# A change to a kernel

A Trainium2 kernel in raw Bass. Each change is traced through the code before it is run; then its result is given, and at the end why.

## The inputs

From the reference program:

~~~python
D_MODEL = 1024
BATCH = 1
SEQ = 256
DEPTH = 2
N_A = DEPTH // 2
N_B = DEPTH - N_A
HEAD_DIM = 64
CHUNK = 128
N_SG = 12
SG_WIDTH = N_SG * HEAD_DIM
DIL_PAIRS = ((128, 1), (512, 4), (2048, 16))
HEADS_PER_DIL = 4
N_DIL_HEADS = HEADS_PER_DIL * len(DIL_PAIRS)
DIL_Q_WIDTH = N_DIL_HEADS * HEAD_DIM
DIL_OUT_WIDTH = HEADS_PER_DIL * HEAD_DIM
N_MEM = 256
MEM_HEADS = 4
MEM_WIDTH = MEM_HEADS * HEAD_DIM
N_EXPERTS = 16
N_EXPERT_GROUPS = 4
EXPERTS_PER_GROUP = N_EXPERTS // N_EXPERT_GROUPS
TOP_K = 2
D_EXPERT = 1024
MOE_BLOCK = 128
ALPHA = (2 * DEPTH) ** 0.25
BETA = (8 * DEPTH) ** -0.25
LN_EPS = 1e-5
ATT_SCALE = 1.0 / math.sqrt(HEAD_DIM)
RET_HEADS = 8
RET_DK = 64
RET_DV = 128
RET_CHUNK = 128
RET_THETA = 10000.0
DSA_HEADS = 8
DSA_DIM = 64
ROT_DIM = DSA_DIM // 4
ROPE_THETA = 500000.0
IDX_HEADS = 4
IDX_DIM = 64
TOPK_MAX = 256
Q_BLOCK = 128
RWKV_HEADS = 8
RWKV_DIM = 64
DECAY_LORA = 64
AAA_LORA = 64
GATE_LORA = 128
RWKV_GN_EPS = 64e-5
D_FF = 2816
RMS_EPS = 1e-6
def setup_inputs(seed=0):
    out = dict(first_inputs(seed))
    for name, value in second_inputs(seed + 1).items():
        if name != "x":
            out[name + "_2"] = value
    return out
def setup_inputs(seed=0):
    import zlib
    import numpy as np
    out = dict(_drawn_inputs(seed))
    spreads = {}
    factors = {'sg_ln_g': 7.659,
     'sg_ln_b': 3.231,
     'norm_ffa_2': 2.7,
     'rwkv_w2_2': 8.0,
     'rwkv_a0_2': 2.848,
     'rwkv_k_k_2': 26.378,
     'rwkv_k_a_2': 5.21,
     'rwkv_ln_w_2': 16.819,
     'rwkv_ln_b_2': 23.986,
     'norm_ffb_2': 4.198,
     'norm_final_2': 22.842}
    for name, (base, spread) in spreads.items():
        noise = np.random.default_rng([zlib.crc32(name.encode()), seed]).standard_normal(out[name].shape)
        drawn = base * np.exp(spread * noise) if base else spread * noise
        out[name] = __import__('jax').numpy.asarray(drawn.astype(out[name].dtype))
    for name, factor in factors.items():
        out[name] = (out[name] * factor).astype(out[name].dtype)
    return out
~~~

## The kernel

This version passes the check below. Parts that the changes do not touch are left out, as marked.

~~~python
from contextlib import ExitStack
import math
import numpy as np
import concourse.bass as bass
from concourse import mybir
F32 = mybir.dt.float32
F32R = mybir.dt.float32r
I32 = mybir.dt.int32
ALU = mybir.AluOpType
ACT = mybir.ActivationFunctionType
AX = mybir.AxisListType
P = 128
D = 1024
KC = D // P
SEQ = 256
T = SEQ // P
LAYERS = 2
HD = 64
SG = 768
N_SG = SG // HD
# ... lines 21 to 28 left out
RH, RDV = 8, 128
# ... lines 30 to 34 left out
CH = 64
ALPHA = (2 * LAYERS) ** 0.25
LN_EPS, RMS_EPS, GN_EPS = 1e-5, 1e-6, 64e-5
SCALE = 1.0 / math.sqrt(HD)
# ... lines 39 to 41 left out
DECAY = math.exp(-0.5)
# ... lines 43 to 46 left out
BANKS = 4
# ... lines 48 to 77 left out
def constants():
# ... lines 79 to 82 left out
    one["ident"] = np.eye(P, dtype=f)
    one["before"] = (s < t).astype(f)
    one["ones"] = np.ones((P, P), f)
    one["zeros"] = np.zeros((P, P), f)
    one["iota"] = np.broadcast_to(np.arange(CAP, dtype=f) + 1, (P, CAP))
    one["causal_qp"] = (s <= t).astype(f)
    q = (i[:, None, None] + P * np.arange(T)[None, :, None])
    k = np.arange(SEQ)[None, None, :]
    one["reldist"] = (k - q).astype(f).reshape(P, -1)
    for d in DILATIONS:
        ok = (k <= q) & ((q - k) % d == 0) & ((q - k) // d <= DIL_WINDOW)
# ... lines 94 to 103 stand in the diff
    m = 1
    while m < CH:
        lv.append(((sc // (2 * m) == tc // (2 * m)) & (sc % (2 * m) < m) & (tc % (2 * m) >= m)).astype(f))
        m *= 2
    two["levels"] = np.concatenate(lv, 1)
    two["ident_chunk"] = (sc == tc).astype(f)
    two["ones"] = np.ones((P, P), f)
    two["headsum"] = ((s // HD) == (t // HD)).astype(f)
    gam = np.log(1.0 - 2.0 ** (-5.0 - np.arange(RH, dtype=np.float64)))
    rel = np.arange(SEQ)[None, None, :] - i[:, None, None]
    dec = np.where(rel >= 0, np.exp(gam[None, :, None] * np.maximum(rel, 0)), 0.0) * HD ** -0.5
    two["decay"] = dec.astype(f).reshape(P, -1)
# ... lines 116 to 139 left out
    def next(self, k=1):
        self.n += k
        return self.value(self.n)
# ... lines 143 to 147 left out
    def take(self):
        place, turn = self.n % self.size, self.n // self.size
        self.n += 1
        return place, turn
# ... lines 152 to 154 left out
def build(nc, a, out, regions=("A", "moe0", "B", "moe1", "two"), layers_two=LAYERS):
    (c1_at, _), (c2_at, _) = constants()
    NC = max(max(v[1] for v in c1_at.values()), max(v[1] for v in c2_at.values()))
    with ExitStack() as ctx:
        def sb(name, shape, dt=F32):
            return ctx.enter_context(nc.sbuf_tensor(name, shape, dt))
# ... lines 161 to 169 left out
        XT, XH = sb_twice("x_chan", [P, KC, SEQ])
        H, H_parts = sb_twice("h_tok", [P, T, D])
        GB = sb("norm_gain_bias", [P, 2, D])
        C = sb("tables", [P, NC + 512])
        ARENA = 21760
        W, W_parts = sb_twice("arena", [P, ARENA])
        ps = ctx.enter_context(nc.psum_tensor("psum", [P, 8, 512], F32))
# ... lines 177 to 194 left out
        def tab(at, name, *shape):
            lo, hi = at[name]
            v = C[:, lo:hi]
            if shape:
                v = v.rearrange("p (a b) -> p a b", b=shape[-1])
            return v
        ident = tab(c1_at, "ident")
# ... lines 202 to 210 left out
        SEMS = {r: stage_semaphores("_" + r, slots) for r, slots in RING_OF.items()}
        s_full, s_free, s_slot, s_acc_full, s_acc_free, s_used, s_v2p, s_a2p, s_v2a, s_a2v = SEMS["A"]
        def use(semaphores):
            nonlocal s_full, s_free, s_slot, s_acc_full, s_acc_free, s_used, s_v2p, s_a2p, s_v2a, s_a2v
            s_full, s_free, s_slot, s_acc_full, s_acc_free, s_used, s_v2p, s_a2p, s_v2a, s_a2v = semaphores
# ... lines 216 to 223 left out
        s_factors = sem("dilated_factors_known")
        s_room = sem("arena_free_for_experts")
# ... lines 226 to 232 stand in the diff
            def __init__(self, eng, name):
                self.e, self.name = eng, name
                self.jobs, self.pieces = Ring(RING_OF["A"]), Ring(BANKS)
                self.next_high, self.in_high = 0, {}
                self.c = {k: Counter(s) for k, s in
                          (("acc", s_acc_full), ("accf", s_acc_free), ("v2p", s_v2p), ("a2p", s_a2p),
                           ("v2a", s_v2a), ("a2v", s_a2v), ("nb", s_nb), ("aj", s_aj),
                           ("hi", s_hi), ("split", s_split),
                           ("gates", s_gates), ("half", s_half), ("x", s_x), ("root", s_root_known), ("exp", s_exp))}
                for k, s in s_load.items():
# ... lines 243 to 302 left out
            def skip(self, k=1):
                self.pieces.n += k
            def take(self):
                return self.pieces.take()[0]
            def filled(self):
                return self.pieces.value((self.pieces.n - 1) // BANKS + 1)
            def emptied(self):
                return self.pieces.value((self.pieces.n - 1) // BANKS + 1)
            def read_out(self, n):
                return self.pieces.value(n // BANKS + 2)
        class Tensor(Engine):
            def pad(self):
                while self.pieces.n % BANKS:
                    b = self.take()
                    self.e.wait_ge(s_free[b], self.emptied())
                    self.e.nop().then_inc(s_full[b], 1)
                while self.jobs.n % self.jobs.size:
                    self.jobs.take()
            def mm(self, *args, **kw):
                return nc.tensor.matmul(*args, **kw)
            def transposes(self, blocks):
                b = self.take()
                self.e.wait_ge(s_free[b], self.emptied())
                for lo, src, rows, cols in blocks:
                    last = nc.tensor.transpose(ps[0:cols, b, lo:lo + rows], src, ident[0:rows, 0:rows])
                last.then_inc(s_full[b], 1)
                return b
# ... lines 330 to 413 left out
        class Lanes(Engine):
            def other_jobs(self, k):
                self.jobs.n += k
            def sync(self):
                self.e.drain()
            def pad(self, owner=False):
                while self.pieces.n % BANKS:
                    if owner:
                        b = self.take()
                        self.e.wait_ge(s_full[b], self.filled())
                        self.e.nop().then_inc(s_free[b], 1)
# ... lines 425 to 430 left out
        def tiny(*shape):
            size = int(np.prod(shape))
            lo = tiny_at[0]
            tiny_at[0] += size
            assert tiny_at[0] <= 1200
            r = small[:, lo:lo + size]
            if len(shape) == 2:
                r = r.rearrange("p (a b) -> p a b", b=shape[1])
            elif len(shape) == 3:
                r = r.rearrange("p (a b c) -> p a b c", b=shape[1], c=shape[2])
            return r
        lay = Layout()
# ... lines 443 to 448 left out
        CAT_L, X_L, MEM_H, MEM_L = (view(lo, KC, SEQ, of=W_parts) for lo in (3584, 5632, 0, 7680))
        special = lay.at
        UG, SGW, SWT = lay(T, 2 * SG), lay(N_SG, P), lay(N_SG, P)
        lay = Layout(special)
        QT, KT, VV = lay(6, SEQ), lay(6, SEQ), lay(T, SG)
        SBUFF, BIAS = lay(2, T, SEQ), lay(2, T, SEQ)
        lay = Layout(after_mem)
# ... lines 456 to 465 left out
        def of_table(lo):
            return C[:, lo:lo + 2 * D].rearrange("p (k n) -> p k n", n=D)
# ... lines 468 to 471 left out
        LSUM, MX, NMX, RCP = (tiny(DIL_HEADS, T) for _ in range(4))
        ST, MVAR, RSTD = tiny(T, 12, 6)[:, :, 0:4, :], tiny(T, 2), tiny(T)
# ... lines 474 to 481 stand in the diff
        WR_FLAT = WR.rearrange("p k n -> p (k n)")
        LOGIT_PARTS = sb("logit_parts", [P, SEQ])
        BR = tiny(EXPERTS)
        LG, PR, SEL, E01, GATES, POS, PSEL = (tiny(T, EXPERTS) for _ in range(7))
        GSUM, PAIR, TOP_GROUP = tiny(T, 12), tiny(T, 4), tiny(T, 8)
        GATHER_COLS = tiny(LAYERS * 2, KC)
        WORK, WORK2, TOP = tiny(T, 24), tiny(T, 24), tiny(T, 8)
        CNT = tiny(8)
        POS2, GT2 = tiny(T, 2), tiny(T, 2)
        LSE, LW = tiny(DIL_HEADS, T), tiny(DIL_HEADS, T)
        LM, LS4 = tiny(DIL_OUT, T), tiny(DIL_OUT, T)
        NPASS = sb("n_passes", [1, 1], I32)
# ... lines 494 to 510 left out
        pe, v, s, g, sp = (Tensor(nc.tensor, "pe"), Lanes(nc.vector, "v"), Lanes(nc.scalar, "s"),
                           Relay(nc.gpsimd, "g"), Stream(nc.sync, "sp"))
# ... lines 513 to 515 left out
        def copy_channels(en, mine, dst, n_chunks, gain=None, bias=None):
            for i, c in enumerate(range(0, n_chunks, 2)):
# ... lines 518 to 523 left out
                for j in range(m):
                    src, o = ps[:, b, j * SEQ:(j + 1) * SEQ], dst[:, c + j, :]
                    if gain is not None:
# ... lines 527 to 529 left out
                        else:
                            last = nc.scalar.activation(o, src, ACT.Identity, scale=gain[:, c + j:c + j + 1],
                                                        bias=bias[:, c + j:c + j + 1])
# ... lines 533 to 544 left out
        def pe_turn_tokens(src=H, ready=None, between=None, ahead=0, turns=0):
# ... lines 546 to 548 left out
            banks = [pe.take() for _ in range(KC // 2)]
# ... lines 550 to 565 left out
        def chunk_ready(entry, k):
            if k % 2 == 0:
                pe.e.wait_ge(s_free[(entry + k // 2) % BANKS], pe.read_out(entry + k // 2))
# ... lines 569 to 578 left out
        def v_scores(heads, probs, bias=None, settle=True):
# ... lines 580 to 601 left out
        def s_scores(heads, probs, bias=False):
            for h in heads:
                if bias:
# ... lines 605 to 607 left out
                    for t in range(T):
                        last = nc.scalar.activation(probs[:, h, t, :], BUF["scores"][:, i, t, :], ACT.Exp,
                                                    bias=NMX[:, h, t:t + 1], accum_out=LSUM[:, h, t:t + 1])
                    last.then_inc(s_a2v, 1)
                else:
# ... lines 613 to 615 left out
                    for t in range(T):
                        last = nc.scalar.activation(probs[:, h, t, :], ps[:, b, t * SEQ:(t + 1) * SEQ], ACT.Exp,
                                                    bias=NMX[:, h, t:t + 1], scale=SCALE,
# ... lines 619 to 706 left out
        def s_load_gb(gain, bias, n, wait=True):
# ... lines 708 to 722 left out
        def copy_piece(en, dst):
            b = en.take()
            en.e.wait_ge(s_full[b], en.filled())
            if en is s:
                nc.scalar.activation(dst, heads2(b), ACT.Copy).then_inc(s_free[b], 1)
            else:
                nc.vector.tensor_copy(dst, heads2(b)).then_inc(s_free[b], 1)
        def v_take_acc(dst):
            v.e.wait_ge(s_acc_full, v.c["acc"].next())
            nc.vector.tensor_copy(dst, ps[:, 4, :].rearrange("p (c n) -> p c n", n=SEQ)).then_inc(s_acc_free, 1)
# ... lines 733 to 758 left out
        def v_add_experts(l, between=None):
# ... lines 760 to 770 left out
            for t in range(T):
# ... lines 772 to 777 left out
                nc.vector.bn_aggr(MVAR[:, t, :], ST[:, t, 0:2, :]).then_inc(s_v2a, 1)
# ... lines 779 to 785 left out
        def pe_a():
            pe.e.wait_ge(s_load["ident"], 16)
            pe_keep_busy(9)
            pe.e.wait_ge(s_load["mem"], 16)
            pe.to_channels(H, KC)
            mem, x = (MEM_H, MEM_L), (XH, X_L)
            pe_chan(mem, 0)
            pe.e.wait_ge(s_load["x"], 16)
# ... lines 794 to 797 left out
            pe.e.wait_ge(s_free[done % BANKS], pe.read_out(done))
            for i in range(2 * SG // BLK):
# ... lines 800 to 804 left out
                if i == 1:
                    pe.e.wait_ge(s_load["sgw"], 32)
                    for i4 in range(2):
# ... lines 808 to 815 stand in the diff
            pe.e.wait_ge(s_v2p, pe.c["v2p"].next())
            for i in range(3):
# ... lines 818 to 825 left out
            pe.e.wait_ge(s_free[(q_piece) % BANKS], pe.read_out(q_piece))
# ... lines 827 to 849 left out
            for n in (pe.pieces.n - 2, pe.pieces.n - 1):
                pe.e.wait_ge(s_free[n % BANKS], pe.read_out(n))
        def s_a():
            s.e.dma_start(C[:, 0:P], a["tables1"][:, 0:P]).then_inc(s_load["ident"], 16)
# ... lines 854 to 883 left out
            for i in range(LAYERS):
                for j, x in enumerate((a["ln1_g"], a["ln1_b"])):
                    s.e.dma_start(GATHER_COLS[:, 2 * i + j, :].rearrange("p (j k) -> p j k", k=2),
                                  x[i].rearrange("(j q k) -> q j k", q=P, k=2)).then_inc(s_load["route_bias_cols"], 16)
# ... lines 888 to 891 left out
        def v_a():
# ... lines 893 to 905 left out
            v.e.wait_ge(s_load["tables1"], 16)
            def masked(i):
                b = v.take()
                v.e.wait_ge(s_full[b], v.filled())
                for j in range(4):
                    last = nc.vector.tensor_tensor(SWT[:, i * 4 + j, :], ps[:, b, j * P:(j + 1) * P],
                                                   tab(c1_at, "causal_qp"), ALU.mult)
# ... lines 913 to 916 left out
            v.skip()
            masked(2)
# ... lines 919 to 925 stand in the diff
            v.e.wait_ge(s_load["gb"], 32)
            v_norm(UG[:, :, SG:2 * SG], SG, LN_EPS, GB[:, 0, 0:SG], GB[:, 1, 0:SG])[-1].then_inc(s_v2p, 1)
# ... lines 928 to 946 left out
            nc.vector.nop().then_inc(s_v2p, 1)
# ... lines 948 to 974 left out
        def sp_a():
            sp.blocks(a["w_mem_k"][0], 0, MEM_W)
            sp.e.dma_start(H[:, :, :], a["mem"].rearrange("(t p) n -> p t n", p=P)).then_inc(s_load["mem"], 16)
            sp.blocks(a["w_mem_v"][0], 0, MEM_W)
            sp.e.dma_start(X[:, :, :], a["x"].rearrange("(t p) n -> p t n", p=P)).then_inc(s_load["x"], 16)
            sp.blocks(a["w_in_a"], 0, (RAW - 2) * BLK)
            sp.e.dma_start(C[:, P:a["tables1"].shape[1]], a["tables1"][:, P:]).then_inc(s_load["tables1"], 16)
            sp.e.dma_start(SGW[:, :, :], a["sg_w"].rearrange("g p q -> p g q")).then_inc(s_load["sgw"], 16)
            sp.e.dma_start(SGBR[:, :], a["sg_b"]).then_inc(s_load["sgw"], 16)
            sp.e.dma_start(WR[:, :, :], a["w_router"].rearrange("(k p) n -> p k n", p=P)).then_inc(s_load["router"], 16)
            sp.e.dma_start(BR[:, :], a["b_router"].partition_broadcast(P)).then_inc(s_load["route_bias_cols"], 16)
# ... lines 986 to 991 stand in the diff
            sp.blocks(a["w_out_a"], 0, D)
        slopes = [float(2.0 ** (-8.0 * (h + 1) / DIL_HEADS)) for h in range(DIL_HEADS)]
# ... lines 994 to 996 left out
        def pe_score_pair(p, q, k):
            banks = []
            for _ in range(2):
                banks.append(pe.take())
                pe.e.wait_ge(s_free[banks[-1]], pe.emptied())
            for t in range(T):
                for i, h in enumerate((2 * p, 2 * p + 1)):
                    last = pe.mm(ps[:, banks[i], t * SEQ:(t + 1) * SEQ], q(h)[:, t * P:(t + 1) * P], k(h),
                                 start=True, stop=True)
                    if t == T - 1:
                        last.then_inc(s_full[banks[i]], 1)
# ... lines 1008 to 1012 left out
        def pe_value_pair(p, turned, out, val, probs):
            for n in turned:
                pe.e.wait_ge(s_free[n % BANKS], pe.read_out(n))
# ... lines 1016 to 1019 left out
        def pe_b():
# ... lines 1021 to 1028 left out
            pe.e.wait_ge(s_free[q_piece % BANKS], pe.read_out(q_piece))
# ... lines 1030 to 1035 left out
            for n in k_pieces:
                pe.e.wait_ge(s_free[n % BANKS], pe.read_out(n))
            def score(p):
                pe_score_pair(p, lambda h: QT[rows_of(h), h // 2, :], lambda h: KT[rows_of(h), h // 2, :])
            def values(p, turned):
                if p % 2 == 0:
                    done = v_pieces[p // 2]
                    pe.e.wait_ge(s_free[done % BANKS], pe.read_out(done))
# ... lines 1044 to 1059 left out
            def memory_values(heads, pieces):
                for h, n in zip(heads, pieces):
                    pe.e.wait_ge(s_free[n % BANKS], pe.read_out(n))
# ... lines 1063 to 1119 left out
        def s_b():
# ... lines 1121 to 1124 left out
            gain, bias = norm_col("ln2_g", 0), norm_col("ln2_b", 0)
            for c in range(0, KC, 2):
                b = s.take()
                s.e.wait_ge(s_full[b], s.filled())
                for j in range(2):
                    last = nc.scalar.activation(XH[:, c + j, :], ps[:, b, j * SEQ:(j + 1) * SEQ], ACT.Identity,
                                                scale=gain[:, c + j:c + j + 1], bias=bias[:, c + j:c + j + 1])
# ... lines 1132 to 1191 left out
        def v_b():
# ... lines 1193 to 1196 left out
            gain, bias = norm_col("ln2_g", 0), norm_col("ln2_b", 0)
# ... lines 1198 to 1279 left out
            sums = [LSE[:, d * 4:(d + 1) * 4, :] for d in range(3)]
# ... lines 1281 to 1354 left out
        def pe_moe(l):
# ... lines 1356 to 1404 left out
            def step(j, opened, act, spares=(None, None)):
                rows = []
# ... lines 1407 to 1425 left out
            def half_step(half, opened):
                rows = []
# ... lines 1428 to 1512 left out
        def s_moe(l):
# ... lines 1514 to 1546 left out
            for k in range(4):
                gain, bias = (GATHER_COLS[:, 2 * l + x, k:k + 1] for x in range(2))
                last = nc.scalar.activation(XG[:, k, :], ps[:, b, k * P:(k + 1) * P], ACT.Identity,
                                            scale=gain, bias=bias)
# ... lines 1551 to 1560 left out
        def v_moe(l):
# ... lines 1562 to 1717 left out
            for k in range(4):
                gain, bias = (GATHER_COLS[:, 2 * l + x, 4 + k:5 + k] for x in range(2))
# ... lines 1720 to 1863 left out
        PV = tiny(PV_N)
        PV_BOTH = tiny(LAYERS * PV_STEP)
        OMMU, OMKA = tiny(RW_CHUNKS), tiny(4)
# ... lines 1867 to 1873 stand in the diff
        lay = Layout()
        AH, AL, XL = (lay(n, SEQ, of=W_parts) for n in (D_FF // P, D_FF // P, KC))
        FSIL, FTMP, RATE = lay(2, SEQ), lay(2, SEQ), lay(SEQ)
        HALF_RATE = tiny(T)
        HIGH = [ring_parts[:, RAW + i, :] for i in range(HIGHS)] + [H_parts.rearrange("p t n -> p (t n)")]
        lay = Layout()
# ... lines 1880 to 1883 left out
        RVT, RGT, QKT, STM, RO = lay(T, D), lay(T, D), lay(KC, SEQ), lay(4, 384), lay(T, D)
# ... lines 1885 to 1887 left out
        lay = Layout(branch)
        DCT = lay(KC, SEQ)
        IS, RL, WORKD, MASK = lay(T, SEQ), lay(T, SEQ), lay(T, SEQ), lay(T, SEQ)
        DPRB, DSB, DPTR = lay(DH, T, SEQ), lay(2, T, SEQ), lay(4, T, SEQ)
# ... lines 1892 to 1899 stand in the diff
        NGT = VCM.rearrange("p a b -> p (a b)").rearrange("p (t n) -> p t n", t=T)
# ... lines 1901 to 1907 stand in the diff
        YTS, MTMPS = YO, view(7680, T, BLK)
        GATES_S = [view(lo, T, BLK) for lo in (15360, 15872, 4608, 5120)]
        YOH, YOL = view(11264, 4, SEQ, of=W_parts), view(12288, 4, SEQ, of=W_parts)
        GATES_W = view(4096, T, D)
        AM, YM = view(4096, 2 * WH, CH), view(14336, 2 * WH, CH)
# ... lines 1913 to 1918 stand in the diff
        def v_rms(between=None):
            for t in range(T):
# ... lines 1921 to 1926 left out
        def s_rate(t):
# ... lines 1928 to 1930 left out
            nc.scalar.activation(RSTD[:, t:t + 1], SS[:, t:t + 1], ACT.Sqrt, bias=EPS[:, :],
                                 scale=1.0 / D).then_inc(s_root_known, 1)
# ... lines 1933 to 1967 left out
        def pe_tok(act, entry=None, first_inc=None, late=None):
# ... lines 1969 to 1971 left out
            for t in range(T):
                for k in range(KC):
                    if entry is not None and t == 0:
                        chunk_ready(entry, k)
                    if late is not None and t == 0 and k == KC - 2:
                        pe.e.wait_ge(s_free[late % BANKS], pe.read_out(late))
# ... lines 1978 to 2001 left out
        def s_high(dst, gain, n_chunks=KC, first=0):
            for c in range(first, n_chunks, 2):
                b = s.take()
                s.e.wait_ge(s_full[b], s.filled())
                for j in range(2):
                    last = nc.scalar.activation(dst[:, c + j, :], ps[:, b, j * SEQ:(j + 1) * SEQ], ACT.Copy,
                                                scale=1.0 if gain is None else gain[:, c + j:c + j + 1])
                last.then_inc(s_a2v, 1)
        def v_low(dst, high, gain, n_chunks=KC, first=0):
# ... lines 2011 to 2080 left out
        def s_ffn(gain, ahead=None):
# ... lines 2082 to 2085 left out
            for i in range(FF_STEPS):
# ... lines 2087 to 2089 left out
                for j in range(2):
# ... lines 2091 to 2093 left out
                    s.e.wait_ge(s_v2a, s.c["v2a"].next())
                    nc.scalar.activation(FSIL[:, j, :], FTMP[:, j, :], ACT.Silu).then_inc(s_a2v, 1)
# ... lines 2096 to 2103 left out
        def v_ffn(gain, ahead=None):
# ... lines 2105 to 2107 left out
            for i in range(FF_STEPS):
# ... lines 2109 to 2112 left out
                banks = []
# ... lines 2114 to 2121 left out
                for j, (b, full) in enumerate(banks):
                    v.e.wait_ge(s_full[b], full)
                    nc.vector.tensor_tensor(FTMP[:, j, :], ps[:, b, 0:SEQ], RATE[:, :], ALU.mult).then_inc(s_v2a, 1)
                v.sync()
                for j, (b, _) in enumerate(banks):
                    v.e.wait_ge(s_a2v, v.c["a2v"].next())
# ... lines 2128 to 2142 left out
            nc.vector.nop().then_inc(s_acc_free, 1)
# ... lines 2144 to 2164 left out
            sp.load(wo[(FF_STEPS - 1) * BLK:, :], 2, D)
        def s_params(l):
# ... lines 2167 to 2173 stand in the diff
                for l in range(LAYERS):
                    lo = l * PV_STEP + at
                    s.e.dma_start(ROWS[lo:lo + n, :], a[name + "_2"][l:l + 1, :].rearrange("o (c p) -> (o c) p", p=P))\
                        .then_inc(s_load["rows"], 16)
                at += n
        def pe_params():
            pe.e.wait_ge(s_load["rows"], 16 * LAYERS * len(PV_ROWS))
            pe.transposes([(0, ROWS[:, :], P, P)])
        def v_params():
            b = v.take()
            v.e.wait_ge(s_full[b], v.filled())
            nc.vector.tensor_copy(PV_BOTH[:, :], ps[:, b, 0:LAYERS * PV_STEP]).then_inc(s_free[b], 1)
# ... lines 2186 to 2198 left out
        def s_merge_retention():
            for n in range(4):
                s_ahead(18 + 2 * n, 19 + 2 * n)
                if n >= 2:
                    s.e.wait_ge(s_free[(s.pieces.n - 3) % BANKS], s.read_out(s.pieces.n - 3))
                b = s.take()
                s.e.wait_ge(s_full[b], s.filled())
                nc.scalar.activation(GATEB[:, n % 2], heads2(b), ACT.Sigmoid).then_inc(s_free[b], 1)
                s.skip()
        def v_merge_retention(n):
# ... lines 2209 to 2211 left out
            v.e.wait_ge(s_free[(v.pieces.n - 2) % BANKS], v.read_out(v.pieces.n - 2))
# ... lines 2213 to 2218 left out
        def pe_merge_sparse(n):
            pe_tok((XH, XLM))
            sparse_slot[0] = pe.gemm_tok(YTS, kc=4, col=(n % 2) * BLK, width=2 * BLK,
                                         slot=sparse_slot[0] if n % 2 else None)
        def s_merge_sparse(n):
            b = s.take()
            s.e.wait_ge(s_full[b], s.filled())
            nc.scalar.activation(GATES_S[n], heads2(b), ACT.Sigmoid).then_inc(s_free[b], 1)
# ... lines 2227 to 2232 left out
        def v_merge_sparse(n):
            v.skip()
            b = v.take()
            v.e.wait_ge(s_full[b], v.filled())
            v.e.wait_ge(s_free[(v.pieces.n - 2) % BANKS], v.read_out(v.pieces.n - 2))
            v_add_gated(n, b, GATES_S[n], MTMPS[:, :, :])
            v.sync()
# ... lines 2240 to 2334 left out
        def s_retention():
# ... lines 2336 to 2348 left out
            for h0 in range(0, RH, 2):
                b = s.take()
                s.e.wait_ge(s_full[b], s.filled())
                dst = RO[:, :, h0 * RDV:(h0 + 2) * RDV].rearrange("p t (h n) -> p t h n", h=2)
# ... lines 2353 to 2509 left out
        def v_sparse():
# ... lines 2511 to 2545 left out
            def softmax_head(h):
# ... lines 2547 to 2555 left out
                nc.vector.tensor_scalar(NMX[:, h, :], MX[:, h, :], -1.0, None, ALU.mult).then_inc(s_v2a, 1)
# ... lines 2557 to 2578 left out
            nc.vector.nop().then_inc(s_acc_free, 1)
        def g_sparse():
            g.skip(4 + IH)
            g_merge_retention()
            g.skip(2)
# ... lines 2584 to 2590 stand in the diff
            pe.e.wait_ge(s_v2p, pe.c["v2p"].next())
            for c in range(0, n_chunks, 2):
# ... lines 2593 to 2615 left out
        def v_rates_of_tokens(first, second, op1, op2):
# ... lines 2617 to 2620 left out
            nc.vector.nop().then_inc(s_v2a, 1)
        def v_reciprocal_of_rates():
            v.e.wait_ge(s_a2v, v.c["a2v"].next())
# ... lines 2624 to 2627 left out
        def pe_rwkv():
# ... lines 2629 to 2643 left out
            pe.e.wait_ge(s_acc_free, pe.c["accf"].peek())
            pe_merge_sparse(0)
# ... lines 2646 to 2662 stand in the diff
                for j in range(2):
# ... lines 2664 to 2679 stand in the diff
            pe.e.wait_ge(s_v2p, pe.c["v2p"].next())
            for x in (BK[:, 0], BK[:, 1], VCM):
                for t in range(T):
                    pe.transposes([(c * P, x[:, c, t * P:(t + 1) * P], P, P) for c in range(4)])
            for h in range(WH):
                b = pe.take()
                pe.e.wait_ge(s_free[b], pe.emptied())
                for i in range(2):
                    for n in range(N_CH):
                        tok = slice(n * CH, (n + 1) * CH)
# ... lines 2690 to 2704 left out
            def settled(k=2):
                for n in range(k):
                    pe.e.wait_ge(s_free[(pe.pieces.n - 1 - n) % BANKS], pe.read_out(pe.pieces.n - 1 - n))
# ... lines 2708 to 2712 left out
            for lv in range(1, n_levels):
                pe.e.wait_ge(s_v2p, pe.c["v2p"].next())
                y_at = {}
                for i in (0, WH):
                    if x_at[i] % BANKS != pe.pieces.n % BANKS:
                        pe.e.wait_ge(s_free[x_at[i] % BANKS], pe.read_out(x_at[i]))
                    y_at[i] = product(AM, XM, i)
                for i in (0, WH):
                    pe.e.wait_ge(s_free[y_at[i] % BANKS], pe.read_out(y_at[i]))
# ... lines 2722 to 2748 left out
            for n in range(N_CH):
# ... lines 2750 to 2752 left out
                if n:
# ... lines 2754 to 2768 left out
                    pe.e.wait_ge(s_free[(pe.pieces.n - 3) % BANKS], pe.read_out(pe.pieces.n - 3))
                    pe.e.wait_ge(s_free[(pe.pieces.n - 2) % BANKS], pe.read_out(pe.pieces.n - 2))
# ... lines 2771 to 2801 left out
            pe_headsum_of_tokens(TMP)
            gate_products(4)
# ... lines 2804 to 2810 stand in the diff
            nc.scalar.activation(LR[0:64, 0, :], LR[0:64, 0, :], ACT.Tanh)
            nc.scalar.activation(LR[:, 1, :], LR[:, 1, :], ACT.Sigmoid).then_inc(s_a2p, 1)
# ... lines 2813 to 2847 stand in the diff
            s_ahead(37)
            for i in range(3):
# ... lines 2850 to 2884 left out
            for i in range(2):
                s.e.wait_ge(s_v2a, s.c["v2a"].next())
                nc.scalar.activation(flat(YOH[:, 2 * i:2 * i + 2, :]), flat(YO[:, 2 * i:2 * i + 2, :]),
                                     ACT.Copy).then_inc(s_a2v, 1)
            s_part_high()
        def v_shifted_channels(c):
            dst = [WR_[:, c] for c in range(4)] + [WK_[:, c] for c in range(4)] + [VCM[:, c] for c in range(4)] \
# ... lines 2892 to 2904 left out
        def v_rwkv():
# ... lines 2906 to 2909 left out
            nc.vector.nop().then_inc(s_v2a, 1)
            for c in range(4):
                nc.vector.tensor_scalar(KKN[:, c], WK_[:, c], pv("rwkv_k_k")[:, c:c + 1], None, ALU.mult)
            v.sync()
            nc.vector.tensor_tensor(TMP[:, :, :], KKN[:, :, :], KKN[:, :, :], ALU.mult).then_inc(s_v2p, 1)
# ... lines 2915 to 2933 stand in the diff
                                        ALU.mult, ALU.add)
            v.sync()
            nc.vector.tensor_tensor(WK_[:, :, :], WK_[:, :, :], AR[:, 0], ALU.mult)
            v.sync()
            nc.vector.tensor_tensor(AR[:, 1], WK_[:, :, :], WR_[:, :, :], ALU.mult)
            v.sync()
# ... lines 2940 to 2957 stand in the diff
            nc.vector.tensor_copy(PC[:, :, :], PI.rearrange("p c (n j) -> p c n j", j=CH)[:, :, :, CH - 1])
            v.sync()
            nc.vector.tensor_tensor(BK[:, 0], BK[:, 0], IPI[:, :, :], ALU.mult).then_inc(s_v2p, 1)
            v_ahead(35)
            v_merge_sparse(2)
            v_merge_sparse(3)
# ... lines 2964 to 3055 left out
            nc.vector.nop().then_inc(s_v2p, 1)
# ... lines 3057 to 3069 left out
            for c in range(0, 4, 2):
                b = v.take()
                v.e.wait_ge(s_full[b], v.filled())
                for j in range(2):
                    y = YO[:, c + j]
                    last = nc.vector.scalar_tensor_tensor(y, y, pv("rwkv_ln_w")[:, c + j:c + j + 1],
# ... lines 3076 to 3078 left out
            for c in (0, 2):
                nc.vector.tensor_tensor(YO[:, c:c + 2, :], YO[:, c:c + 2, :], BON[:, c:c + 2, :], ALU.add).then_inc(s_v2a, 1)
            for c in (0, 2):
                v.e.wait_ge(s_a2v, v.c["a2v"].next())
                nc.vector.tensor_tensor(YOL[:, c:c + 2, :], YO[:, c:c + 2, :], f32(YOH[:, c:c + 2, :]),
                                        ALU.subtract).then_inc(s_v2p, 1)
            v_part_low()
        def g_rwkv():
# ... lines 3087 to 3095 stand in the diff
            g.skip(6 + WH + 2 + 6 * (n_levels - 2) + 4 + 4 + 6 * N_CH - 4 + 5)
        def pe_two():
            pe.stage("two")
            for l in range(layers_two):
# ... lines 3100 to 3105 left out
                pe.e.wait_ge(s_load["tables2"], 16)
# ... lines 3107 to 3118 left out
        def s_two():
# ... lines 3120 to 3122 left out
            for l in range(layers_two):
                if l == 0:
                    s_ffn_early()
                s_ffn(pv("norm_ffa"), lambda: s_ahead(0, 1))
                if l == 0:
                    s.e.dma_start(C[:, P:a["tables2"].shape[1]], a["tables2"][:, P:]).then_inc(s_load["tables2"], 16)
                    s.e.dma_start(GB[:, 0, :], a["norm_final_2"].partition_broadcast(P)).then_inc(s_load["gb"], 16)
                s_params(l)
                s_rms()
# ... lines 3132 to 3138 stand in the diff
                s_ffn_early()
                s.skip(4)
                s_root_table()
                s_ffn(pv("norm_ffb"), s_ffn_early if l + 1 < layers_two else None)
            s_rms()
        def v_two():
            v.stage("two")
# ... lines 3146 to 3150 left out
            v.e.wait_ge(s_load["gb"], 160)
# ... lines 3152 to 3158 left out
            for l in range(layers_two):
# ... lines 3160 to 3164 left out
                v.e.wait_ge(s_load["tables2"], 16)
# ... lines 3166 to 3181 left out
                nc.vector.nop().then_inc(s_free[b], 1)
                v_ffn(pv("norm_ffb"), (lambda: early_and_params(l + 1)) if l + 1 < layers_two else None)
            v.e.wait_ge(s_load["gb"], 176)
# ... lines 3185 to 3271 left out
    (_, tables1), (_, tables2) = constants()
# ... lines 3273 to 3290 left out
~~~

## The check

Each version is built for the chip and then run in the instruction-level simulator with its race detector on. The run must end, and the outputs must be finite and agree with the reference within bounds. A version can fail by a data race, a semaphore race, a deadlock, NaN or inf, wrong values, a read of memory that it has not written, or a refusal by the build. The simulator fills memory that was never written with NaN and refuses most reads of bytes that still belong to an earlier tile.

## Change 1, to the kernel above

~~~diff
--- before.py
+++ after.py
@@ -94,10 +94,7 @@
         one[f"dil{d}"] = np.where(ok, 0.0, NEG).astype(f).reshape(P, -1)
     two = {}
     two["ident"] = one["ident"]
-    same = (s // CH) == (t // CH)
-    strict = ((s < t) & same).astype(f)
-    incl = ((s <= t) & same).astype(f)
-    two["cumulate"] = np.concatenate([strict, incl], 1)
+    two["within_chunk"] = np.broadcast_to((np.arange(SEQ) % CH != 0).astype(f), (P, SEQ))
     sc, tc = s % CH, np.arange(CH)[None, :]
     two["chunk_masks"] = np.concatenate([sc < tc, sc <= tc] * 4, 1).astype(f)
     lv = []
@@ -226,7 +223,7 @@
         s_gained = sem("gain_and_bias_read")
         s_spare = [sem(f"spare_rows_loaded{i}") for i in range(SPARES)]
         s_load = {n: sem(f"loaded_{n}") for n in
-                  ("norms", "x", "mem", "tables1", "tables2", "ident", "sgw", "router", "route_bias_cols", "gb", "rows", "lora", "w0")}
+                  ("norms", "x", "mem", "tables1", "tables2", "ident", "sgw", "router", "route_bias_cols", "gb", "rows", "lora")}
         s_out = sem("stored")
         block = ctx.enter_context(nc.Block())
         class Engine:
@@ -474,8 +471,9 @@
         EPS, LNEPS, READY = tiny(1), tiny(1), tiny(1)
         SGB = tiny(N_SG)
         NORMS = (("ln1_g", 0), ("ln1_b", 0), ("ln1_g", 1), ("ln1_b", 1), ("ln2_g", 0), ("ln2_b", 0))
-        NORM_COLS = tiny(len(NORMS) * KC)
-        NORM_ROWS = sb("norm_rows", [len(NORMS) * KC, P])
+        NORM_N, W0_N = len(NORMS) * KC, LAYERS * 4
+        NORM_COLS = tiny(NORM_N + W0_N)
+        NORM_ROWS = sb("norm_rows", [NORM_N + W0_N, P])
         TOP2, LOW2, BEST = tiny(T * GROUPS, 2), tiny(T * GROUPS, 2), tiny(T * GROUPS)
         SGBR = sb("sg_bias_rows", [N_SG, P])
         WR = sb("router_weights", [P, KC, EXPERTS])
@@ -808,8 +806,8 @@
                         pe.transposes([(j * P, SGW[:, i4 * 4 + j, :], P, P) for j in range(4)])
                 if i == 2:
                     pe.transposes([(j * P, SGW[:, 8 + j, :], P, P) for j in range(4)])
-                    pe.e.wait_ge(s_load["norms"], 16 * len(NORMS))
-                    pe.transposes([(0, SGBR[:, :], N_SG, P), (64, NORM_ROWS[:, :], len(NORMS) * KC, P)])
+                    pe.e.wait_ge(s_load["norms"], 16 * (len(NORMS) + 1))
+                    pe.transposes([(0, SGBR[:, :], N_SG, P), (64, NORM_ROWS[:, :], NORM_N + W0_N, P)])
             pe_chan(x)
             q_piece = pe.pieces.n - 1
             pe_chan(mem)
@@ -919,7 +917,7 @@
             b = v.take()
             v.e.wait_ge(s_full[b], v.filled())
             nc.vector.tensor_copy(SGB[:, :], ps[:, b, 0:N_SG])
-            nc.vector.tensor_copy(NORM_COLS[:, :], ps[:, b, 64:64 + len(NORMS) * KC]).then_inc(s_free[b], 1)
+            nc.vector.tensor_copy(NORM_COLS[:, :], ps[:, b, 64:64 + NORM_N + W0_N]).then_inc(s_free[b], 1)
             for _ in range(4):
                 v_part_low()
             v.skip(3)
@@ -986,6 +984,8 @@
             for i, (name, l) in enumerate(NORMS):
                 sp.e.dma_start(NORM_ROWS[i * KC:(i + 1) * KC, :], a[name][l:l + 1, :].rearrange("o (c p) -> (o c) p", p=P))\
                     .then_inc(s_load["norms"], 16)
+            sp.e.dma_start(NORM_ROWS[NORM_N:NORM_N + W0_N, :], a["rwkv_w0_2"].rearrange("l (c p) -> (l c) p", p=P))\
+                .then_inc(s_load["norms"], 16)
             sp.blocks(a["w_in_a"], (RAW - 2) * BLK, 2 * SG + MEM_W)
             sp.blocks(a["w_mem_k"][1], 0, MEM_W)
             sp.blocks(a["w_mem_v"][1], 0, MEM_W)
@@ -1867,7 +1867,6 @@
         SS = tiny(T)
         ROWS = sb("parameter_rows", [P, P])
         LORA, G2 = GB[:, 1, 0:512], GB[:, 1, 512:1024]
-        W0B = C[:, NC:NC + 512]
         PC = tiny(4, 4)
         RSS = tiny(T, RH)
         WI = tiny(T, IH)
@@ -1892,8 +1891,8 @@
         TOP8, RCP_TOK = tiny(T, 8), tiny(T, DH)
         RATES = view(branch + KC * SEQ, 2, SEQ)
         lay = Layout()
-        WR_, WK_, LR, WA, KKN, LWT, PI, IPI = (lay(4, SEQ), lay(4, SEQ), lay(2, SEQ), lay(4, SEQ), lay(4, SEQ),
-                                               lay(T, 512), lay(4, SEQ), lay(4, SEQ))
+        WR_, WK_, LR, WA, KKN, LW_, PI, IPI = (lay(4, SEQ), lay(4, SEQ), lay(2, SEQ), lay(4, SEQ), lay(4, SEQ),
+                                               lay(4, SEQ), lay(4, SEQ), lay(4, SEQ))
         MT = view(0, 2 * WH, 4 * CH)
         lay = Layout(8192)
         VCM = lay(4, SEQ)
@@ -1901,7 +1900,7 @@
         WG, BON, AR, BK = lay(4, SEQ), lay(4, SEQ), lay(2, 4, SEQ), lay(2, 4, SEQ)
         TOK = [lay(T, 512), view(5632, T, 512), view(6656, T, 512)]
         lay(KC, SEQ)
-        PEX = lay(4, SEQ)
+        CUM = lay(4, SEQ)
         UT = lay(T, 512)
         TMP = UT.rearrange("p t n -> p (t n)").rearrange("p (a b) -> p a b", b=SEQ)
         YO, SST = lay(4, SEQ), lay(4, HD)
@@ -1913,6 +1912,8 @@
         XM = BK[:, 0].rearrange("p a b -> p (a b)").rearrange("p (i n) -> p i n", n=CH)
         lo = 8192 + (1 + 1 + 1 + 2 + 2 + 3) * 1024
         XTM = view(lo, 2 * WH, CH)
+        def decay_bias(l):
+            return NORM_COLS[:, NORM_N + 4 * l:NORM_N + 4 * (l + 1)]
         def pv(name, n=None):
             lo = PV_AT[name]
             return PV[:, lo:lo + PV_ROWS[name]]
@@ -2167,7 +2168,6 @@
             s.e.dma_start(LORA[0:64, :], of_layer("rwkv_w2_2", l)).then_inc(s_load["lora"], 16)
             s.e.dma_start(LORA[64:128, :], of_layer("rwkv_a2_2", l)).then_inc(s_load["lora"], 16)
             s.e.dma_start(G2[:, :], of_layer("rwkv_g2_2", l)).then_inc(s_load["lora"], 16)
-            s.e.dma_start(W0B[:, :], a["rwkv_w0_2"][l].partition_broadcast(P)).then_inc(s_load["w0"], 16)
         def s_load_rows():
             at = 0
             for name, n in PV_ROWS.items():
@@ -2584,7 +2584,7 @@
             g.freed()
             g.skip(2 * DH - 2 + 2)
             g.c["acc"].n += 1
-        masks, cumulate = tab(c2_at, "chunk_masks"), tab(c2_at, "cumulate")
+        masks, within_chunk = tab(c2_at, "chunk_masks"), tab(c2_at, "within_chunk")
         head_sum = tab(c2_at, "headsum")
         ones2 = tab(c2_at, "ones")
         def pe_headsum(src, n_chunks=4):
@@ -2646,17 +2646,17 @@
             pe_headsum_of_tokens(TMP)
             pe.e.wait_ge(s_load["lora"], pe.c["l_lora"].next(3))
             pe.e.wait_ge(s_a2p, pe.c["a2p"].next())
-            for t in range(T):
-                b = pe.take()
-                pe.e.wait_ge(s_free[b], pe.emptied())
-                pe.mm(ps[:, b, :], LR[0:64, 0, t * P:(t + 1) * P], LORA[0:64, :], start=True, stop=True).then_inc(s_full[b], 1)
-                b = pe.take()
-                pe.e.wait_ge(s_free[b], pe.emptied())
+            for c in (0, 2):
+                banks = []
+                for _ in range(2):
+                    banks.append(pe.take())
+                    pe.e.wait_ge(s_free[banks[-1]], pe.emptied())
                 for j in range(2):
-                    c = 2 * t + j
-                    last = pe.mm(ps[:, b, j * SEQ:(j + 1) * SEQ], LORA[64:128, c * P:(c + 1) * P],
-                                 LR[64:128, 0, :], start=True, stop=True)
-                last.then_inc(s_full[b], 1)
+                    for x, rows in enumerate((slice(0, 64), slice(64, 128))):
+                        last = pe.mm(ps[:, banks[x], j * SEQ:(j + 1) * SEQ], LORA[rows, (c + j) * P:(c + j + 1) * P],
+                                     LR[rows, 0, :], start=True, stop=True)
+                        if j:
+                            last.then_inc(s_full[banks[x]], 1)
             for c in range(0, 4, 2):
                 b = pe.take()
                 pe.e.wait_ge(s_free[b], pe.emptied())
@@ -2664,16 +2664,8 @@
                     last = pe.mm(ps[:, b, j * SEQ:(j + 1) * SEQ], G2[:, (c + j) * P:(c + j + 1) * P],
                                  LR[:, 1, :], start=True, stop=True)
                 last.then_inc(s_full[b], 1)
-            pe.e.wait_ge(s_a2p, pe.c["a2p"].next(T))
-            for c in range(4):
-                b = pe.take()
-                pe.e.wait_ge(s_free[b], pe.emptied())
-                for t in range(T):
-                    last = pe.mm(ps[:, b, t * 2 * P:(t + 1) * 2 * P], LWT[:, t, c * P:(c + 1) * P], cumulate,
-                                 start=True, stop=True)
-                last.then_inc(s_full[b], 1)
+            pe_merge_sparse(1)
             pe_to_heads(RSS)
-            pe_merge_sparse(1)
             pe_headsum(AR[:, 1])
             pe_merge_sparse(2)
             pe_merge_sparse(3)
@@ -2804,7 +2796,7 @@
             pe_to_heads(RSS)
             gate_products(12)
             pe.e.wait_ge(s_v2p, pe.c["v2p"].next())
-        def s_rwkv():
+        def s_rwkv(l):
             s.skip(6)
             s_ahead(*range(27, 34))
             s.e.wait_ge(s_v2a, s.c["v2a"].next())
@@ -2813,35 +2805,27 @@
             s_merge_sparse(0)
             s_ahead(34)
             s.skip()
-            for t in range(T):
-                s.skip()
-                s.e.wait_ge(s_v2a, s.c["v2a"].next(2 if t == 0 else 1))
-                nc.scalar.activation(LWT[:, t, :], LWT[:, t, :], ACT.Sigmoid).then_inc(s_a2p, 1)
-                b = s.take()
-                s.e.wait_ge(s_full[b], s.filled())
-                for j in range(2):
-                    c = 2 * t + j
-                    last = nc.scalar.activation(WA[:, c, :], ps[:, b, j * SEQ:(j + 1) * SEQ], ACT.Sigmoid,
-                                                bias=pv("rwkv_a0")[:, c:c + 1])
-                last.then_inc(s_free[b], 1)
+            for c0 in (0, 2):
+                for dst, bias in ((LW_, decay_bias(l)), (WA, pv("rwkv_a0"))):
+                    b = s.take()
+                    s.e.wait_ge(s_full[b], s.filled())
+                    for j in range(2):
+                        c = c0 + j
+                        last = nc.scalar.activation(dst[:, c, :], ps[:, b, j * SEQ:(j + 1) * SEQ], ACT.Sigmoid,
+                                                    bias=bias[:, c:c + 1])
+                    last.then_inc(s_free[b], 1)
             for c in range(0, 4, 2):
                 b = s.take()
                 s.e.wait_ge(s_full[b], s.filled())
                 nc.scalar.activation(flat(WG[:, c:c + 2, :]), ps[:, b, :], ACT.Copy).then_inc(s_free[b], 1)
+            s.e.wait_ge(s_v2a, s.c["v2a"].next())
             nc.scalar.activation(RSS[:, :, :], RSS[:, :, :], ACT.Sqrt).then_inc(s_a2v, 1)
-            def by_token_tile(x, c):
-                return x[:, c, :].rearrange("p (t n) -> p t n", t=T)
-            for c in range(4):
-                b = s.take()
-                s.e.wait_ge(s_full[b], s.filled())
-                sums = ps[:, b, :].rearrange("p (t m n) -> p m t n", t=T, m=2)
-                nc.scalar.activation(by_token_tile(PI, c), sums[:, 1], ACT.Exp, scale=-DECAY)
-                nc.scalar.activation(by_token_tile(IPI, c), sums[:, 1], ACT.Exp, scale=DECAY)
-                nc.scalar.activation(by_token_tile(PEX, c), sums[:, 0], ACT.Exp, scale=-DECAY).then_inc(s_free[b], 1)
-            s.skip(2)
+            s.e.wait_ge(s_v2a, s.c["v2a"].next())
+            nc.scalar.activation(PI[:, :, :], CUM[:, :, :], ACT.Exp, scale=-DECAY)
+            nc.scalar.activation(IPI[:, :, :], CUM[:, :, :], ACT.Exp, scale=DECAY).then_inc(s_a2v, 1)
             s_merge_sparse(1)
             s_ahead(35)
-            s.skip(2)
+            s.skip(2 + 2)
             s_merge_sparse(2)
             s_ahead(36)
             s_merge_sparse(3)
@@ -2915,19 +2899,17 @@
             v_ahead(33)
             v_merge_sparse(0)
             v_rates_of_tokens(1.0, 1e-24, ALU.mult, ALU.max)
-            v.e.wait_ge(s_load["w0"], v.c["l_w0"].next())
-            rates = v.pieces.n + 1
-            for t in range(T):
-                b = v.take()
-                v.e.wait_ge(s_full[b], v.filled())
-                nc.vector.tensor_tensor(LWT[:, t, :], ps[:, b, :], W0B[:, :], ALU.add).then_inc(s_free[b], 1)
-                v.sync()
-                nc.vector.nop().then_inc(s_v2a, 1)
-                v.skip()
+            decays = v.pieces.n
+            v.skip(4)
             v_ahead(34)
-            v.skip(6)
+            v.skip(2)
+            for n in (decays, decays + 2):
+                v.e.wait_ge(s_free[n % BANKS], v.read_out(n))
+            for c in range(4):
+                last = nc.vector.tensor_tensor_scan(CUM[:, c, :], within_chunk, LW_[:, c, :], 0.0, ALU.mult, ALU.add)
+            last.then_inc(s_v2a, 1)
             v_reciprocal_of_rates()
-            for n in (rates, rates + 2):
+            for n in (decays + 1, decays + 3):
                 v.e.wait_ge(s_free[n % BANKS], v.read_out(n))
             for c in range(4):
                 nc.vector.tensor_scalar(AR[:, 0, c], WA[:, c], pv("rwkv_k_a")[:, c:c + 1], OMKA[:, c:c + 1],
@@ -2940,18 +2922,21 @@
             for c in range(4):
                 last = nc.vector.tensor_scalar(AR[:, 1, c], AR[:, 1, c], pv("rwkv_r_k")[:, c:c + 1], None, ALU.mult)
             last.then_inc(s_v2p, 1)
+            v_merge_sparse(1)
             for c in range(0, 4, 2):
                 b = v.take()
                 v.e.wait_ge(s_full[b], v.filled())
                 kk = flat(KKN[:, c:c + 2])
                 nc.vector.tensor_tensor(kk, kk, ps[:, b, :], ALU.mult).then_inc(s_free[b], 1)
-            v_merge_sparse(1)
             for c in range(0, 4, 2):
                 b = v.take()
                 v.e.wait_ge(s_full[b], v.filled())
                 nc.vector.tensor_tensor(flat(BON[:, c:c + 2]), ps[:, b, :], flat(VCM[:, c:c + 2]),
                                                ALU.mult).then_inc(s_free[b], 1)
-            nc.vector.tensor_tensor(AR[:, 0], PEX[:, :, :], KKN[:, :, :], ALU.mult)
+            v.e.wait_ge(s_a2v, v.c["a2v"].next())
+            by_chunk = [x.rearrange("p c (n j) -> p (c n) j", j=CH) for x in (AR[:, 0], PI, KKN)]
+            nc.vector.tensor_tensor(by_chunk[0][:, :, 1:CH], by_chunk[1][:, :, 0:CH - 1], by_chunk[2][:, :, 1:CH], ALU.mult)
+            nc.vector.tensor_copy(by_chunk[0][:, :, 0:1], by_chunk[2][:, :, 0:1])
             nc.vector.tensor_tensor(AR[:, 1], PI[:, :, :], WR_[:, :, :], ALU.mult)
             nc.vector.tensor_tensor(BK[:, 0], KKN[:, :, :], WA[:, :, :], ALU.mult)
             nc.vector.tensor_tensor(BK[:, 1], WK_[:, :, :], IPI[:, :, :], ALU.mult)
@@ -3087,9 +3072,9 @@
             for _ in range(6):
                 g.freed()
             g_merge_sparse(0)
-            g.skip(1 + 6 + 4 + 2)
+            g.skip(1 + 6)
             g_merge_sparse(1)
-            g.skip(2)
+            g.skip(2 + 2)
             g_merge_sparse(2)
             g_merge_sparse(3)
             n_levels = int(math.log2(CH))
@@ -3132,7 +3117,7 @@
                 s_high(XH, pv("norm_mix"))
                 s_retention()
                 s_sparse()
-                s_rwkv()
+                s_rwkv(l)
                 s_merge_rwkv()
                 s_high(XH, None)
                 s_ahead(41, 42)
~~~

### Trace

1. The hunks, in order.
   - Table `cumulate` (128+128 = 256 columns) becomes `within_chunk` (256 columns).
   - Load semaphore `w0` is dropped.
   - `NORM_ROWS`/`NORM_COLS` grow from 48 to 56.
   - PE's `norms` wait rises to 16*7, and the transpose takes 56 rows.
   - The copy to `NORM_COLS` widens to 56.
   - SP adds one DMA of `rwkv_w0_2` into rows 48..55.
   - `W0B` is removed.
   - `LWT` becomes `LW_` (arena 4608..5632), channel-major.
   - `PEX` becomes `CUM`.
   - `decay_bias` is added, and the `W0B` DMA is removed.
   - The PE decay products are transposed. The four cumulate products and the a2p wait go, and `pe_merge_sparse(1)` moves before `pe_to_heads`.
   - ScalarE takes the sigmoids with bias and two whole-tensor exponentials.
   - VectorE scans, moves `v_merge_sparse(1)` before the `kk` products, and builds `AR[:, 0]` from shifted `PI`.
   - GpSimd's skips change, and `s_rwkv(l)` gains its argument.

2. Does the table layout shift? Both entries are 256 wide, so later offsets and `NC` stay. `np.arange(SEQ) % CH != 0` gives 0 at columns 0, 64, 128, 192 and 1 elsewhere, broadcast to (128, 256). `v.e.wait_ge(s_load["tables2"], 16)` stands before `v_rwkv`, so the table is loaded.

3. Norm rows: 6*8 = 48, plus 2*4 = 8, makes 56. The transpose writes `ps[0:128, b, 64:120]` and the copy reads 64:120. Seven DMAs of 16 give 112, which is the wait. Row 48+4l+c holds chunk c of layer l, and `decay_bias(l)` selects columns 48+4l..48+4l+3. Are the columns written before ScalarE reads them? VectorE copies them in `v_a`, and the decay sigmoid is reached only through later VectorE signals such as `s.e.wait_ge(s_v2a, ...)` in `s_rwkv`. The tiny pool grows by 8 against its 1200 limit; its total cannot be formed from the printed lines.

4. Decay products. For c=0: `banks` = pieces n, n+1. Stationary `LORA[0:64, 0:128]` and moving `LR[0:64, 0, :]` give [128, 256] in bank n; rows 64:128 go to bank n+1. j=1 fills columns 256..511 and signals each bank. c=2 uses n+2, n+3. Could two row tiles write one bank together? x selects the bank, so they differ, as the Trainium skill's PSUM page asks of different row tiles. Each matmul is a complete start/stop group over its own columns. ScalarE takes LW_, WA, LW_, WA, in the same order.

5. Piece numbering, with n = 0 at `decays`. PE: decay/a 0..3, G2 4,5, merge one 6,7, heads 8,9, headsum 10,11, merge two from 12. ScalarE: takes 0..3 and 4,5, merge one at 6, then `s.skip(2 + 2)` reaches 12. VectorE: `skip(4)`, `skip(2)` gives 6, merge one 6,7, `kk` 8,9, `BON` 10,11. GpSimd: 1+6, merge one, 2+2. All agree.

6. Semaphore balance. The removed PE wait `next(T)` on a2p goes with the two removed `LWT` sigmoid increments. On v2a, the rates nop and the last scan now supply two, and ScalarE waits twice: before Sqrt and before Exp. On a2v, Sqrt and the second Exp supply two, and VectorE waits in `v_reciprocal_of_rates` and before `AR[:, 0]`.
   Can the two engines block each other? ScalarE frees pieces 0..5 before its first wait for VectorE there. The scan waits only for pieces 0 and 2. The Exp then follows, and the merge-one gate follows the Exp. No cycle appears.

7. Scan and algebra. The state is 0 or the previous state, plus `LW_`: an inclusive sum restarted per 64 columns. `PI` = exp(-DECAY*CUM). The exclusive factor at j is `PI` at j-1, and 1 at j = 0, which the copy of `KKN` supplies. The rearrange to 16 groups of 64 is contiguous. Values are right.

8. Aliases. `GATES_S[2]` and `GATES_S[3]` lie at 4608 and 5120, inside `LW_`. `s_merge_sparse(2)` writes there after ScalarE has waited for the scan's v2a, so the scan's read is done. `CUM` lies at 18432, past the preceding 2048-word block, where `PEX` was. Its first writer, the scan, waits on s_free of pieces fed by later PE work.

9. Now the moved block on VectorE. Before the change the order was the two `kk` products, `v_merge_sparse(1)`, the two `BON` products, then `AR[:, 0]` from `KKN`. `v_merge_sparse` contains `v.sync()`, which is `self.e.drain()`. That drain stood between the write `nc.vector.tensor_tensor(kk, kk, ps[:, b, :], ALU.mult)` and the readers of `KKN`. What orders them now?

10. The new run, contiguous in the hunk: `v_merge_sparse(1)`; `kk` at c=0 writes `KKN[:, 0:2]` and at c=2 `KKN[:, 2:4]`; two `BON` products; a wait on a2v; then `tensor_tensor(by_chunk[0][:, :, 1:CH], ..., by_chunk[2][:, :, 1:CH])`, the `tensor_copy` of `by_chunk[2][:, :, 0:1]`, and `BK[:, 0]`, all reading `KKN`. No `v.sync()` lies between.

11. Could a semaphore carry the order instead? `kk` increments s_free of pieces 8 and 9. The `BON` waits are s_full of 10 and 11; PE fills those after banks last used by 6 and 7 are freed, and after a v2p raised before `kk`. Pieces 8 and 9 are needed empty only for 12 and 13, which VectorE reaches after these readers. The a2v wait is met by the Exp, which depends on the scan, earlier than `kk`. No wait returns the completion of `kk` to VectorE.

12. Does VectorE queue order close it? The Trainium skill's VectorE page says the flush between operations does not make a same-engine read after write safe. It also reports that one intervening operation removes the stale read measured on silicon, and here two `BON` operations intervene, so stale values are not certain. An ordering edge is still missing. The same function drains over such a distance: `BK[:, 0]` is written, `BK[:, 1]` and `PC` follow, and `v.sync()` still comes before `BK[:, 0]` is read back.

13. Other VectorE dependences. `AR[:, 1]` is overwritten after PE's headsum read, which s_full of 10 and 11 covers. The two `AR[:, 0]` writes are disjoint. `CUM` goes to ScalarE through v2a. `PI` and `IPI` come back through a2v.

14. Weighing: the arithmetic, counts and aliases hold. The one fault found is the `KKN` write by `kk` against its readers on the same engine, left unordered when the merge carried its drain away. It lies on every schedule. The forecast is a report by the race detector at that point, with the remaining doubt being whether two intervening operations count as order.

Verdict before the run: it fails with a data race (chance of passing: 10 in 100).

### Result

The version failed with a data race.

~~~text
RaceCondition: Single-core race (core 0)
READ(arena) without proper synchronization with prior op WRITE(arena) which is DVE instruction #1010, but this READ is only synchronized with DVE instructions through #1009.
Prior Instruction I-18181 : DVE TensorTensor wait:S[piece_full3_two]>=30 out=[dt.float32@arena_set+3584:[[21760, 128], [1, 512]]] in=[dt.float32@arena_set+3584:[[21760, 128], [1, 512]], dt.float32@psum_set+1536:[[4096, 128], [1, 512]]] op=AluOpType.mult  update:S[piece_free3_two]++1
Current Instruction I-18189 : DVE TensorTensor wait:S[scalar_to_vector_two]>=39 out=[dt.float32@arena_set+11265:[[21760, 128], [64, 16], [1, 63]]] in=[dt.float32@arena_set+5632:[[21760, 128], [64, 16], [1, 63]], dt.float32@arena_set+3585:[[21760, 128], [64, 16], [1, 63]]] op=AluOpType.mult 
~~~

## Trying a fix

Step 11 found it. DVE write I-18181 is the second `kk` product, writing arena 3584 to 4095, which is `KKN[:, 2:4]`. I-18189 is the shifted product reading `KKN` from 3585, synchronized only through #1009. The repair is a drain after `kk`, now that the moved merge no longer provides one.

~~~diff
--- before.py
+++ after.py
@@ -2935,4 +2935,5 @@
                                                ALU.mult).then_inc(s_free[b], 1)
             v.e.wait_ge(s_a2v, v.c["a2v"].next())
+            v.sync()
             by_chunk = [x.rearrange("p c (n j) -> p (c n) j", j=CH) for x in (AR[:, 0], PI, KKN)]
             nc.vector.tensor_tensor(by_chunk[0][:, :, 1:CH], by_chunk[1][:, :, 0:CH - 1], by_chunk[2][:, :, 1:CH], ALU.mult)
~~~

The added `v.sync()` drains VectorE after both `kk` products and before the shifted product, the boundary copy and `BK[:, 0]`, so all three readers of `KKN` are ordered. A drain takes no piece and raises no semaphore, so counts and space stay the same. It waits only for VectorE's own earlier work, so it adds no cycle. The remaining risk is a later fault in the unprinted lines or the second layer that this stop hid. Chance of passing: 88 in 100.

The patched version passed the check.

The pass confirms that one drain before the readers of `KKN` is enough. It cures the fault by restoring the missing order; a drain right after the `kk` loop, which is where the merge's drain stood before the change, would also order these readers, but was not run. The cause says "the second `kk` product" and "`KKN[:, 2:4]`", but arena 3584 to 4095 is `KKN[:, 0:2]`, written by the first, c=0. The patched version was not run on a chip.

## Why change 1 failed

Before the change, the drain inside `v_merge_sparse(1)` stood between both `kk` products and every later reader of `KKN`. The rule that decides the case is in the message: queue order on VectorE does not synchronise a later read of the same bytes. The Trainium skill's VectorE page agrees that the pipeline flush makes no same-engine read after write safe.

On a chip the harm is unclear: that page reports one intervening operation removing the stale read, and the two `BON` products intervene.

The trace in hindsight. Steps 9 to 11 decided it, and they hold: the drain moved ahead of `kk`, no `v.sync()` is left before the readers, and no wait brings the completion of `kk` back to VectorE.

The message settles the doubt in step 14: intervening operations do not count as order for the checker, since after the reported write the c=2 `kk` product and the two `BON` products all intervene.

Step 3 left the tiny pool's total open, since not all its lines are printed; the build got past that assert. Step 11 leans on `pe_headsum`, of whose body only the v2p wait and the loop header are printed. No second fault showed: the patched version adds one drain and passes.

To carry over. When a change moves a VectorE block that contains a drain, list each write and later read on that engine that the drain used to separate, and find a drain or a completion wait that still separates them; other instructions in between do not count for the race detector.
